# A change to a kernel

A Trainium2 kernel in raw Bass. Each change is traced through the code before it is run; then its result is given, and at the end why.

## The inputs

From the reference program:

~~~python
D_MODEL = 1024
BATCH = 1
SEQ = 256
DEPTH = 2
N_MEM = 256
HEAD_DIM = 64
EPS = 1e-6
MASK_VALUE = -1e9
LB_FLOOR = 1e-30
FOX_W = D_MODEL // 4
FOX_H = FOX_W // HEAD_DIM
FOX_BLOCK = 128
HG_W = D_MODEL // 4
HG_H = HG_W // HEAD_DIM
HG_K = HEAD_DIM
HG_V = HEAD_DIM
HG_CHUNK = 64
M2_W = D_MODEL // 2
M2_P = HEAD_DIM
M2_H = M2_W // M2_P
M2_G = 2
M2_N = 128
M2_CONV = 4
M2_CHUNK = 128
M2_CONV_CH = M2_W + 2 * M2_G * M2_N
D_MIX = FOX_W + HG_W + M2_W
IN_SPLITS = (FOX_W, FOX_W, FOX_W, FOX_H, HG_W, HG_W, HG_W, HG_W, M2_W, M2_CONV_CH, M2_H)
D_IN = 3 * FOX_W + FOX_H + 4 * HG_W + M2_W + M2_CONV_CH + M2_H
XA_H = 4
XA_D = D_MODEL // XA_H
D_FF = 128 * ((8 * D_MODEL // 3 + 127) // 128)
N_EXPERTS = 8
TOP_K = 2
MOE_BLOCK = 128
N_DENSE = (DEPTH + 1) // 2
N_MOE = DEPTH // 2
kernel_name = 'hybrid_fox_hgrn2_ssd_moe_trunk'
~~~

The reference program's inputs, by name, type and shape:

~~~text
x: float32 [1, 256, 1024]
mem: float32 [1, 256, 1024]
mix_norm_w: float32 [2, 1024]
w_in: float32 [2, 1024, 3340]
fox_f_bias: float32 [2, 4]
fox_norm_w: float32 [2, 256]
hg_lb_raw: float32 [2, 256]
hg_norm_w: float32 [2, 256]
m2_conv_w: float32 [2, 4, 1024]
m2_conv_b: float32 [2, 1024]
m2_dt_bias: float32 [2, 8]
m2_a_log: float32 [2, 8]
m2_d: float32 [2, 8]
m2_norm_w: float32 [2, 512]
w_out: float32 [2, 1024, 1024]
xa_norm_w: float32 [2, 1024]
xa_mem_norm_w: float32 [2, 1024]
xa_w_q: float32 [2, 1024, 1024]
xa_w_kv: float32 [2, 1024, 2048]
xa_w_o: float32 [2, 1024, 1024]
ffn_norm_w: float32 [2, 1024]
ffn_w1: float32 [1, 1024, 5632]
ffn_w2: float32 [1, 2816, 1024]
moe_router: float32 [1, 1024, 8]
moe_w1: float32 [1, 8, 1024, 5632]
moe_w2: float32 [1, 8, 2816, 1024]
final_norm_w: float32 [1024]
~~~

## The kernel

This version passes the check below. Parts that the changes do not touch are left out, as marked.

~~~python
from contextlib import ExitStack
import numpy as np
import concourse.bass as bass
from concourse import mybir
ALU = mybir.AluOpType
ACT = mybir.ActivationFunctionType
F32 = mybir.dt.float32
F32R = mybir.dt.float32r
U32 = mybir.dt.uint32
AX = mybir.AxisListType
P = 128
D = 1024
S = 256
NT = S // P
# ... lines 15 to 19 left out
DH = 64
FOX_H, HG_H, M2_H = 4, 4, 8
# ... lines 22 to 25 left out
NL = len(LEVELS) + 2
WIDE = (5, 6, 7)
MASKED = NL - 1 - len(WIDE)
# ... lines 29 to 32 left out
HRING = 3
# ... lines 34 to 38 left out
FFN_CHUNKS = W1_CHUNKS + W2_CHUNKS
# ... lines 40 to 86 left out
def build(nc, x, mem, par, con, lvl, lin_w, ffn_w, out):
    groups = []
    for layer in range(DEPTH):
# ... lines 90 to 95 left out
    def evac_count(g):
        return sum(by_dve(q) == by_dve(g) for q in groups[:GI[g] + 1] if q[0] != "w1")
    def chunk0(layer, name=None):
        base = layer * (LIN_CHUNKS + FFN_CHUNKS)
        return base + (LIN_CHUNKS if name is None else CIDX[name, 0])
# ... lines 101 to 106 left out
    with ExitStack() as ctx:
# ... lines 108 to 113 left out
        arena = sb("arena", [P, ARENA])
# ... lines 115 to 121 left out
        xn = sb("xn", [P, NT, D])
# ... lines 123 to 139 left out
        def carve(at, *shape):
            n = int(np.prod(shape))
            assert at + n <= ARENA, at + n
            v = arena[:, at:at + n]
            if len(shape) == 1:
                return v
            names = "abcd"[:len(shape)]
            return v.rearrange(f"p ({' '.join(names)}) -> p {' '.join(names)}",
                               **{c: s for c, s in zip(names[1:], shape[1:])})
        def const(name):
            return consts[:, CCOL[name][0]:CCOL[name][1]]
        def par_(name, layer=None):
            a, b = PCOL[name if layer is None else (name, layer)]
            return params[:, a:b]
# ... lines 154 to 156 left out
        zs = carve(1536, NT, 512)
        Qf = carve(2560, FOX_H, S)
        vtok = carve(3584, NT, 512)
# ... lines 160 to 166 left out
        ScO = carve(9760, HG_H, P)
# ... lines 168 to 170 left out
        he = carve(13344, 2 * S)
        hr = carve(13856, 2 * S)
        Dl = carve(13344, 2, 2 * S)
# ... lines 174 to 180 stand in the diff
        Wm = carve(9760, NT, 2, P)
        Km = carve(2560, 2, S)
        Qm = carve(3072, 2, S)
        ytmp = carve(3584, NT, 512)
# ... lines 185 to 199 left out
        xnh, xnl = (over(name, at, NT * D).rearrange("p (t d) -> p t d", t=NT)
# ... lines 201 to 211 left out
        X12, AX12, EX12, Z12, ZZ12, PO12, SP12, A12 = (
# ... lines 213 to 222 left out
        ssq = small_(20)
        rstd = small_(20)
# ... lines 225 to 238 left out
        pb = ctx.enter_context(nc.psum_tensor("pb", [P, 8, 512], F32))[:]
# ... lines 240 to 249 left out
        xn_ready = sem("xn_ready")
        xn_act = sem("xn_act")
# ... lines 252 to 260 left out
        lin_act = sem("lin_act")
# ... lines 262 to 289 left out
        hg_sel = sem("hg_sel")
        hg_wide = sem("hg_wide")
        hg_o = sem("hg_o")
        hg_ok = sem("hg_ok")
        m2_t = sem("m2_t")
        m2_xs = sem("m2_xs")
# ... lines 296 to 300 left out
        m2_neg = sem("m2_neg")
        m2_e = sem("m2_e")
        m2_m = sem("m2_m")
# ... lines 304 to 319 left out
        xn_hi = sem("xn_hi")
        xn_lo = sem("xn_lo")
# ... lines 322 to 351 left out
        def projected(eng, name, layer):
            eng.wait_ge(w_used, last_chunk(layer, name) + 1)
# ... lines 354 to 361 left out
        def tile_bank(what, t, b):
            return 4 + b if t == 0 else b if what == "ffn" else 2 + b
        def bank(name, layer):
            return 2 * (GI[name, layer] % 2)
# ... lines 366 to 406 left out
        def _(pool):
            pool.wait_ge(first_in, 32)
            roots = [0]
            def root(cols):
                pool.wait_ge(ss_ready, roots[0] + 1)
                roots[0] += 1
                ss, rs = (v.rearrange("p (t c) -> p t c", c=10)[:, :, cols] for v in (ssq, rstd))
# ... lines 414 to 421 left out
            def exponents(layer, lv):
# ... lines 423 to 443 left out
                nc.gpsimd.tensor_tensor(e[:, :, 1, 64:P], c[:, :, 1, 64:P],
                                        c[:, :, 1, 63:64].to_broadcast([P, 2, 64]), ALU.add).then_inc(pool_c, 1)
# ... lines 446 to 469 left out
        def _(act):
            split, squares = [0], [0]
            def split_to(n):
                while split[0] <= min(n, MOE0 - 1):
                    m = split[0]
                    act.wait_ge(slot_loaded[m % RING], 16 * (m // RING + 1))
                    if m >= HRING:
                        act.wait_ge(w_used, m - HRING + 1)
                    c = slice(0, width(m))
                    nc.scalar.activation(whi[:, m % HRING, c], raw[:, m % RING, c], ACT.Copy).then_inc(hi_ready, 1)
                    split[0] += 1
            def after(name, layer):
                split_to(last_chunk(layer, name) + HRING)
            def mean_square(src, by_dve=True):
# ... lines 484 to 486 left out
                nc.scalar.activation(sq[:, 1, :], src[:, 1, :], ACT.Square, scale=D ** -0.5,
                                     accum_out=ssq[:, 1:2]).then_inc(sq_act, 1)
            def square_tile(t, c=slice(0, D)):
                squares[0] += 1
                act.wait_ge(rows_ready, squares[0])
                nc.scalar.activation(xn[:, t, c], h[:, t, c], ACT.Square, scale=D ** -0.5,
# ... lines 493 to 501 stand in the diff
                    for i in range(2):
                        k = 2 * b + i
                        ins = nc.scalar.activation(dst[:, k, :], pb[:, turn_bank(no, b), i * S:(i + 1) * S], ACT.Copy,
                                                   scale=w[:, k:k + 1])
                    ins.then_inc(xT_hi, 1)
            def turn_out_tile(layer, what, w, t, parts=range(4)):
                for b in parts:
                    act.wait_ge(turned, turn_no(layer, what) + 4 * t + b + 1)
                    for i in range(2):
                        k = 2 * b + i
                        ins = nc.scalar.activation(xTh[:, k, t * P:(t + 1) * P],
                                                   pb[:, tile_bank(what, t, b), i * P:(i + 1) * P], ACT.Copy,
                                                   scale=w[:, k:k + 1])
                    ins.then_inc(xT_hi, 1)
            def take(name, layer, *ops):
                after(name, layer)
                projected(act, name, layer)
                b = bank(name, layer)
                for dst, a, z, func, scale, one in ops:
                    src = pb[:, b:b + 2, a:z] if one is None else pb[:, b + one, a:z]
                    ins = nc.scalar.activation(dst, src, func, scale=scale)
                ins.then_inc(lin_act, 1)
            def first_chunk(p, c):
                act.wait_ge(x_loaded[c], 16 * (1 + p * NE * FFN_CHUNKS // XRING))
                act.wait_ge(w_used, moe_chunk(p) + c - HRING + 1)
                nc.scalar.activation(whi[:, (MOE0 + c) % HRING, :], xraw_slots[c], ACT.Copy).then_inc(hi_ready, 1)
# ... lines 528 to 531 left out
            for layer in range(DEPTH):
                mix_w, gate0 = par_("mix_w", layer), chunk0(layer, PROJ[0][0])
                if layer == 0:
                    act.wait_ge(lbx_ready, 1)
                    nc.scalar.activation(lbe, lbe, ACT.Exp).then_inc(lbx_ready, 1)
# ... lines 537 to 542 left out
                else:
# ... lines 544 to 548 left out
                    act.wait_ge(w_used, chunk0(0) + FFN_CHUNKS)
# ... lines 550 to 555 left out
                if layer == 0:
                    act.wait_ge(tables_in, 32)
                    nc.scalar.activation(router_parts[:, :, 0, :], par_("router").rearrange("p (k e) -> p k e", e=NE),
                                         ACT.Copy).then_inc(router_split, 1)
# ... lines 560 to 605 left out
                nc.scalar.activation(Km, sums, ACT.Identity, scale=less, bias=even).then_inc(m2_rows, 1)
                def take_xbc(i):
# ... lines 608 to 613 left out
                    ins.then_inc(lin_act, 1)
                def last_tap(i):
                    cw, cb = par_("conv_w", layer), par_("conv_b", layer)
                    act.wait_ge(lin_act, evac_count((f"xbc{i}", layer)))
                    for c in range(4 * i, 4 * i + 4):
                        ins = nc.scalar.activation(xcv[:, c, :], xraw[:, c, 3:3 + S], ACT.Identity,
                                                   scale=cw[:, 4 * c + 3:4 * c + 4], bias=cb[:, c:c + 1])
# ... lines 621 to 626 left out
                def select_wide(lv):
                    act.wait_ge(hg_s, layer * NL + lv + 1)
                    act.wait_ge(hg_sel, layer * (MASKED + 1) + MASKED)
# ... lines 630 to 635 left out
                    ins.then_inc(hg_wide, 1)
                for lv in range(1, NL):
                    act.wait_ge(hg_d, layer * (NL - 1) + lv)
                    act.wait_ge(hg_qk, layer * NL + max(1, lv - 1))
                    nc.scalar.activation(El[:, (lv - 1) % 2, :], Dl[:, (lv - 1) % 2, :], ACT.Exp).then_inc(hg_x, 1)
                    if lv == 2:
                        take_xbc(1)
                    if lv == 3:
                        last_tap(1)
                    if lv - 2 in WIDE:
# ... lines 646 to 663 stand in the diff
                turn_out(turn_no(layer, "mixed"), xTh, par_("out_w", layer), range(2, 4))
                after("out0", layer)
                after("out1", layer)
                mean_square(h)
                split_to(chunk0(layer, "xv1") + HRING)
                turn_out(turn_no(layer, "xa"), xTh, par_("xa_w", layer))
                take("xv1", layer, (vX[:, :, 512:1024], 0, 512, ACT.Copy, 1.0, None))
                def queries(i, c):
                    act.wait_ge(w_used, last_chunk(layer, f"xq{i}") + c)
                    k = 4 * i + 2 * c
                    nc.scalar.activation(qX[:, k:k + 2, :].rearrange("p a s -> p (a s)"),
                                         pb[:, bank(f"xq{i}", layer) + c, :], ACT.Copy,
                                         scale=256 ** -0.5).then_inc(lin_act if c else q_half, 1)
# ... lines 677 to 683 left out
                def weights_turned(hd):
                    act.wait_ge(xa_pt, 4 * layer + hd + 1)
                    nc.scalar.activation(PTx[:, hd, :, :].rearrange("p m s -> p (m s)"), pb[:, 4 + hd, :],
                                         ACT.Copy).then_inc(xa_pta, 1)
                def outputs_hi(i):
                    act.wait_ge(xa_o, 4 * layer + 2 * i + 2)
                    nc.scalar.activation(xTh[:, 4 * i:4 * i + 4, :].rearrange("p (b a) s -> p b (a s)", a=2),
                                         pb[:, 4 + 2 * i:6 + 2 * i, :], ACT.Copy).then_inc(xa_oh, 1)
# ... lines 692 to 704 left out
                split_to(last_chunk(layer, "xq1") + 3)
                outputs_hi(0)
                outputs_hi(1)
                split_to(last_chunk(layer, "xo1") + 1)
                if layer == DEPTH - 1:
                    nc.scalar.activation(rank_before, const("before"), ACT.Copy)
                    nc.scalar.activation(rank_ones, const("ones"), ACT.Copy).then_inc(rank_tables, 1)
# ... lines 712 to 718 stand in the diff
                if layer == 0:
                    for j in range(NF // 2):
                        split_to(chunk0(0) + 2 * j + 1 + HRING)
                        act.wait_ge(w_used, chunk0(0) + 2 * j + 2)
                        b = 4 + 2 * (j % 2)
                        nc.scalar.activation(silu[:, j % 2, :, :], pb[:, b:b + 2, 0:S], ACT.Silu).then_inc(silu_ready, 1)
                        act.wait_ge(g_ready, j + 1)
                        nc.scalar.activation(hTh[:, 2 * j:2 * j + 2, :], gated[:, j % 2, :, :],
                                             ACT.Copy).then_inc(hT_hi, 1)
                    split_to(chunk0(0) + FFN_CHUNKS - 3 + HRING)
# ... lines 729 to 737 stand in the diff
            first_chunk(0, 2)
            act.wait_ge(rt_d, 1)
            nc.scalar.activation(ge, gd, ACT.Exp).then_inc(rt_e, 1)
            def experts(p):
                def gathered_hi(pair, phase, b=6):
                    w = par_("ffn_w", 1)
# ... lines 744 to 750 left out
                def outputs_hi(expert):
                    act.wait_ge(w_used, expert * FFN_CHUNKS + MOE0)
                    nc.scalar.activation(yh.rearrange("p (a c) -> p a c", a=2), pb[:, 2:4, :],
                                         ACT.Copy).then_inc(y_hi, 1)
                def selections_turned(pair):
                    act.wait_ge(selT_psum, pair + 1)
                    nc.scalar.activation(selT.rearrange("p e s -> p (e s)"), pb[:, 6, :],
                                         ACT.Copy).then_inc(selT_ready, 1)
                def two_experts(pair, last):
                    for e in range(2):
                        expert = pair * 2 + (e + p * NE)
                        done = [HRING]
                        def split_experts(m):
                            while done[0] <= m and not (last and e * FFN_CHUNKS + done[0] >= 2 * FFN_CHUNKS):
                                c = e * FFN_CHUNKS + done[0]
                                at = pair * (2 * FFN_CHUNKS) + (moe_chunk(p) + c)
                                act.wait_ge(x_loaded[c % XRING], pair * (2 * FFN_CHUNKS // XRING * 16) + 16 * (
                                    c // XRING + 1 + p * NE * FFN_CHUNKS // XRING))
                                act.wait_ge(w_used, at - HRING + 1)
                                nc.scalar.activation(whi[:, (MOE0 + c) % HRING, :], xraw_slots[c % XRING],
                                                     ACT.Copy).then_inc(hi_ready, 1)
                                done[0] += 1
                        outputs_hi(expert)
                        for j in range(NF // 2):
                            split_experts(2 * j + 1 + HRING)
                            act.wait_ge(w_used, expert * FFN_CHUNKS + (MOE0 + 2 * j + 2))
                            nc.scalar.activation(xsilu[:, j % 2, :], pb[:, j % 2, 0:S], ACT.Silu).then_inc(silu_ready, 1)
# ... lines 778 to 797 left out
                nc.scalar.activation(yh[:, 0:512], pb[:, 2, :], ACT.Copy).then_inc(last_hi, 1)
                act.wait_ge(w_used, (p + 1) * NE * FFN_CHUNKS + MOE0)
                nc.scalar.activation(yh[:, 512:D], pb[:, 3, :], ACT.Copy).then_inc(last_hi, 1)
                return more if p == 0 else None
            def hidden_hi(eng, j, expert):
                eng.wait_ge(hid_turned, expert * (NF // 2) + (j + 1))
                nc.scalar.activation(xhTh[:, 2 * j:2 * j + 2, :],
                                     pb[:, 4 + j % 2, 0:2 * P].rearrange("p (f s) -> p f s", f=2),
                                     ACT.Copy).then_inc(hT_hi, 1)
# ... lines 807 to 813 left out
        def _(pe):
            ident = const("ident")
            upto, after, before, ones = const("upto"), const("after"), const("before"), const("ones")
# ... lines 817 to 821 left out
            def turn(no, rows, parts=range(4)):
                pe.wait_ge(xn_ready, rows + 1)
                for b in parts:
                    for i in range(2):
                        k = 2 * b + i
                        for t in range(NT):
                            mm = nc.tensor.transpose(pb[:, turn_bank(no, b), i * S + t * P:i * S + (t + 1) * P],
                                                     xn[:, t, k * P:(k + 1) * P], ident)
                    mm.then_inc(turned, 1)
            def turn_tile(layer, what, t):
                for b in range(4):
                    if what == "mix" and t and b >= 2:
# ... lines 834 to 841 stand in the diff
                nc.tensor.matmul(o, lh, rh, start=first, stop=False)
                nc.tensor.matmul(o, lh, rl, start=False, stop=False)
                return nc.tensor.matmul(o, ll, rh, start=False, stop=last)
            def parts(n):
                return whi[:, n % HRING, 0:width(n)], wlo[:, n % RING, 0:width(n)]
            def columns_ready(layer, what, k, t=0):
                count = 2 * (k // 2) + 2 if what == "ffn" else 4 * t + k // 2 + 1
                pe.wait_ge(xT_lo, turn_no(layer, what) + count)
# ... lines 850 to 863 left out
            def project(name, layer, act_in, chunks=(0, 1), norm=None):
                g = GI[name, layer]
                prev = groups[g - 2]
                if 0 in chunks and g >= 2 and prev[0] != "w1":
                    pe.wait_ge(lin_dve if by_dve(prev) else lin_act, evac_count(prev))
                b = bank(name, layer)
                for c in chunks:
                    n = layer * (LIN_CHUNKS + FFN_CHUNKS) + CIDX[name, c]
                    pe.wait_ge(lo_ready, n + 1)
                    if PROJ[PIDX[name]][1] == "T":
                        w = [part.rearrange("p (k m) -> p k m", k=KT) for part in parts(n)]
                        for i in range(2):
                            for k in range(KT):
                                if norm and c == 0 and i == 0:
                                    columns_ready(layer, norm, k)
                                mm = split_product(pb[:, b + c, i * S:(i + 1) * S],
                                                   [part[:, k, i * P:(i + 1) * P] for part in w],
                                                   [part[:, k, :] for part in act_in], k == 0, k == KT - 1)
                    else:
                        w = [part.rearrange("p (k m) -> p k m", k=KT // 2) for part in parts(n)]
                        for t in range(NT):
                            for kk in range(KT // 2):
                                k = c * (KT // 2) + kk
                                if norm and t == 0:
                                    columns_ready(layer, norm, k)
                                mm = split_product(pb[:, b + t, 0:width(n) // (KT // 2)],
                                                   [part[:, k, t * P:(t + 1) * P] for part in act_in],
                                                   [part[:, kk, :] for part in w], k == 0, k == KT - 1)
                    mm.then_inc(w_used, 1)
            X, M = (xTh, xTl), (memTh, memTl)
            for layer in range(DEPTH):
# ... lines 895 to 897 left out
                else:
                    pe.wait_ge(xn_ready, rows_no(layer, "mix") + 1)
# ... lines 900 to 942 left out
                    nc.tensor.matmul(o[:, 0:P], Wm[:, 0, rnd, :], const("after"), start=True, stop=True)
                    mm = nc.tensor.matmul(o[:, P:S], Wm[:, 1, rnd, :], upto, start=True, stop=True)
                mm.then_inc(m2_c, 1)
                pe.wait_ge(lin_act, evac_count(("fv_hi", layer)))
# ... lines 947 to 959 left out
                for lv in range(NL):
                    n = layer * NL + lv
                    pe.wait_ge(hg_qk, n + 1)
                    if lv - 2 in WIDE:
                        pe.wait_ge(hg_wide, layer * len(WIDE) + lv - 2 - MASKED + 1)
                    elif lv >= 2:
                        pe.wait_ge(hg_sel, layer * (MASKED + 1) + lv - 1)
# ... lines 967 to 980 left out
                            mm = nc.tensor.matmul(pb[:, b + hd % 2, i * P:(i + 1) * P], K[r, o:o + P],
                                                  Q[r, o + P:o + 2 * P], start=True, stop=True)
                    mm.then_inc(hg_s, 1)
# ... lines 984 to 1000 stand in the diff
                        nc.tensor.matmul(pb[:, 4 + i, 0:2 * P], Km[r, rnd, 0:P], Qm[r, rnd, :], start=True, stop=True)
                    for i in range(4):
                        r = slice(32 * i, 32 * i + 32)
# ... lines 1004 to 1012 stand in the diff
                    B, C = xcv[:, 4 + g, :], xcv[:, 6 + g, :]
                    nc.tensor.matmul(pb[:, 4 + g, 0:S], B[:, 0:P], C, start=True, stop=True)
                    nc.tensor.matmul(pb[:, 4 + g, S:S + P], B[:, P:S], C[:, P:S], start=True, stop=True)
                for t in range(NT):
# ... lines 1017 to 1037 stand in the diff
                project("out0", layer, X, (1,), norm="mixed")
                project("out1", layer, X, (1,))
                project("xv1", layer, M)
                turn(turn_no(layer, "xa"), rows_no(layer, "xa"))
                project("xq0", layer, X, norm="xa")
                project("xq1", layer, X, (0,))
                def attend(hd):
                    if hd % 2:
                        pe.wait_ge(lin_act, evac_count((f"xq{hd // 2}", layer)))
# ... lines 1047 to 1090 left out
                pe.wait_ge(xn_act, layer + 1)
                turn_tile(layer, "ffn", 0)
                pe.wait_ge(xn_ready, rows_no(layer, "ffn") + 1)
# ... lines 1094 to 1284 left out
        def _(dve):
            chain, split = [0], [0]
            V = nc.vector
            def link(ins):
                chain[0] += 1
                ins.then_inc(dve_c, 1)
                dve.wait_ge(dve_c, chain[0])
            def split_to(n):
                while split[0] <= min(n, MOE0 - 1):
                    m = split[0]
                    dve.wait_ge(hi_ready, m + 1)
                    c = slice(0, width(m))
                    V.tensor_tensor(wlo[:, m % RING, c], raw[:, m % RING, c], whi[:, m % HRING, c].bitcast(F32),
                                    ALU.subtract).then_inc(lo_ready, 1)
                    split[0] += 1
            def after(name, layer):
                split_to(last_chunk(layer, name) + HRING)
            norms, squares = [0], [0]
            def root():
                norms[0] += 1
                dve.wait_ge(rs_ready, norms[0])
            def rstd_of(src):
# ... lines 1307 to 1310 left out
                V.tensor_scalar(ssq[:, 0:NT], ssq[:, 0:NT], EPS, None, ALU.add).then_inc(ss_ready, 1)
            def normalise(src):
# ... lines 1313 to 1316 left out
                ins.then_inc(xn_ready, 1)
# ... lines 1318 to 1326 left out
            def turn_out_tile(layer, what, w, t, parts=range(4)):
                for b in parts:
                    dve.wait_ge(xT_hi, turn_no(layer, what) + 4 * t + b + 1)
                    for i in range(2):
                        k = 2 * b + i
                        c = slice(t * P, (t + 1) * P)
                        ins = V.scalar_tensor_tensor(out=xTl[:, k, c],
                                                     in0=pb[:, tile_bank(what, t, b), i * P:(i + 1) * P],
                                                     scalar=w[:, k:k + 1], in1=xTh[:, k, c].bitcast(F32),
                                                     op0=ALU.mult, op1=ALU.subtract)
                    ins.then_inc(xT_lo, 1)
            def square_tile1(c, at):
                link(V.scalar_tensor_tensor(out=xn[:, 1, c], in0=h[:, 1, c], scalar=1.0 / D, in1=h[:, 1, c],
                                            op0=ALU.mult, op1=ALU.mult, accum_out=ssq[:, at:at + 1]))
# ... lines 1341 to 1349 stand in the diff
                dve.wait_ge(hi_ready, moe_chunk(p) + c + 1)
                V.tensor_tensor(xlo_slots[c], xraw_slots[c], whi[:, (MOE0 + c) % HRING, :].bitcast(F32),
                                ALU.subtract).then_inc(lo_ready, 1)
            def add_rows(name, layer, half):
                projected(dve, name, layer)
                b = bank(name, layer)
# ... lines 1356 to 1370 left out
            ins.then_inc(xn_ready, 1)
            for layer in range(DEPTH):
                mix_w, gate0 = par_("mix_w", layer), chunk0(layer, PROJ[0][0])
                if layer == 0:
# ... lines 1375 to 1385 left out
                    V.tensor_tensor(lb[:, 0:2], lbe[:, 0:2], lbe[:, 0:2], ALU.subtract)
                    link(V.tensor_tensor(lb[:, 2:4], lbe[:, 0:2], lbe[:, 2:4], ALU.add))
                    link(V.tensor_tensor(lb[:, 2:4], lb[:, 2:4], lbe[:, 0:2], ALU.subtract))
                    V.tensor_scalar(lb1m, lb, -1.0, 1.0, ALU.mult, ALU.add)
                    link(V.tensor_scalar(lbfl, lb, FLOOR, None, ALU.max))
                else:
                    turn_out_tile(layer, "mix", mix_w, 0, range(2))
                    split_to(gate0 + 1)
# ... lines 1394 to 1400 stand in the diff
                normalise(memrows)
                if layer == 0:
                    dve.wait_ge(tables_in, 32)
                    dve.wait_ge(router_split, 1)
                    V.tensor_tensor(router_parts[:, :, 1, :], par_("router").rearrange("p (k e) -> p k e", e=NE),
                                    router_parts[:, :, 0, :].bitcast(F32), ALU.subtract).then_inc(router_split, 1)
# ... lines 1407 to 1411 left out
                dve.wait_ge(lin_act, evac_count(("gate_small", layer)))
# ... lines 1413 to 1421 left out
                def convolve(half):
                    after(f"xbc{half}", layer)
                    dve.wait_ge(lin_act, evac_count((f"xbc{half}", layer)))
# ... lines 1425 to 1477 left out
                V.memset(ScT, 0.0).then_inc(hg_qk, 1)
# ... lines 1479 to 1482 left out
                for t in range(NT):
                    at = Wm[:, t, :, :].rearrange("p r (i x) -> p r i x", x=32)[:, :, :, 0:2]
# ... lines 1485 to 1491 left out
                V.tensor_tensor_scan(hc, const("restart"), hl, 0.0, ALU.mult, ALU.add).then_inc(hg_scan, 1)
# ... lines 1493 to 1513 left out
                def select(lv):
# ... lines 1515 to 1519 left out
                    if lv == NL - 1:
                        V.tensor_copy(ScO.rearrange("p (b h) q -> p b (h q)", b=2),
                                      pb[:, b:b + 2, 0:2 * P]).then_inc(hg_sel, 1)
                    else:
                        if n:
                            dve.wait_ge(hg_sel, n)
                        V.copy_predicated(ScT, lmask[:, lv, :].unsqueeze(1).to_broadcast([P, 8, P]),
                                          pb[:, b:b + 2, :].rearrange("p b (i q) -> p (b i) q", q=P)
                                          ).then_inc(hg_sel, 1)
                for lv in range(1, NL):
                    operands(lv)
                    if lv == 3:
                        convolve(1)
                    if lv - 1 < MASKED:
# ... lines 1534 to 1581 stand in the diff
                link(V.tensor_tensor(om, om, zs, ALU.mult))
                link(V.tensor_tensor(sqh, om, om, ALU.mult))
                link(V.tensor_reduce(ss[:, :, 8:10], sqh.rearrange("p t (h d) -> p t h d", d=256), AX.X, ALU.add))
                V.tensor_scalar(ss[:, :, 8:10], ss[:, :, 8:10], 1.0 / 256, EPS, ALU.mult, ALU.add).then_inc(ss_ready, 1)
                turn_out(turn_no(layer, "mixed"), xTh, xTl, par_("out_w", layer), range(2))
                root()
                for t in range(NT):
                    a = xn[:, t, 512:1024].rearrange("p (h d) -> p h d", d=256)
                    ins = V.tensor_tensor(a, a, bc(rs[:, t, 8:10], 256), ALU.mult)
                ins.then_inc(xn_ready, 1)
# ... lines 1592 to 1598 left out
                dve.wait_ge(lin_dve, evac_count(("out1", layer)))
# ... lines 1600 to 1609 left out
                def softmax_scale(hd):
# ... lines 1611 to 1613 left out
                    V.tensor_tensor(Px[:, c, :], Px[:, c, :], bc(rinv[:, c], S), ALU.mult).then_inc(xa_pn, 1)
# ... lines 1615 to 1617 left out
                def outputs_lo(i):
                    dve.wait_ge(xa_oh, 2 * layer + i + 1)
                    V.tensor_tensor(xTl[:, 4 * i:4 * i + 4, :].rearrange("p (b a) s -> p b (a s)", a=2),
                                    pb[:, 4 + 2 * i:6 + 2 * i, :],
                                    xTh[:, 4 * i:4 * i + 4, :].rearrange("p (b a) s -> p b (a s)", a=2).bitcast(F32),
                                    ALU.subtract).then_inc(xa_ol, 1)
# ... lines 1624 to 1653 left out
                dve.wait_ge(lin_dve, evac_count(("xo0", layer)))
                square_tile1(slice(0, 512), 2)
                squares_of_tile()
                V.tensor_scalar(ssq[:, 0:1], ssq[:, 0:1], EPS, None, ALU.add).then_inc(ss_ready, 1)
                norms[0] += 1
                projected(dve, "xo1", layer)
                add_tile(1, 1).then_inc(lin_dve, 1)
                dve.wait_ge(lin_dve, evac_count(("xo1", layer)))
                square_tile1(slice(512, D), 3)
# ... lines 1663 to 1669 stand in the diff
                        turn_out_tile(layer, "ffn", par_("ffn_w", layer), 0, (b + 1,))
                after("xo1", layer)
                if layer == 0:
                    for j in range(NF // 2):
                        split_to(chunk0(0) + 2 * j + 1 + HRING)
# ... lines 1675 to 1680 left out
                        V.tensor_tensor(hTl[:, 2 * j:2 * j + 2, :], gated[:, j % 2, :, :],
                                        hTh[:, 2 * j:2 * j + 2, :].bitcast(F32), ALU.subtract).then_inc(hT_lo, 1)
                    split_to(chunk0(0) + FFN_CHUNKS - 3 + HRING)
                    def add_tile(t):
                        hh = h[:, t, :].rearrange("p (n c) -> p n c", c=512)
                        return V.tensor_tensor(hh, hh, pb[:, 2 * t:2 * t + 2, :], ALU.add)
                    dve.wait_ge(tile0_done, 2)
# ... lines 1688 to 1699 stand in the diff
            for t in range(NT):
                link(V.max(top8[:, t, :], lg[:, t, :]))
                link(V.max_index(idx8[:, t, :].bitcast(U32), top8[:, t, :], lg[:, t, :]))
                ins = V.tensor_copy(idxf[:, t, :], idx8[:, t, :].bitcast(U32))
            link(ins)
            iota8 = const("iota")[:, 0:NE]
# ... lines 1706 to 1712 left out
            V.tensor_tensor(gd, top8[:, :, 1], top8[:, :, 0], ALU.subtract).then_inc(rt_d, 1)
# ... lines 1714 to 1752 left out
            def experts(p):
                def outputs_lo(count):
                    dve.wait_ge(y_hi, count + 1)
                    V.tensor_tensor(yl.rearrange("p (a c) -> p a c", a=2), pb[:, 2:4, :],
                                    yh.rearrange("p (a c) -> p a c", a=2).bitcast(F32),
                                    ALU.subtract).then_inc(y_lo, 1)
# ... lines 1759 to 1840 left out
def kernel(**inputs):
# ... lines 1842 to 1849 left out
    for l in range(DEPTH):
        heads = np.concatenate([a["fox_norm_w"][l], a["hg_norm_w"][l], a["m2_norm_w"][l]])
# ... lines 1852 to 1901 left out
~~~

## The check

Each version is built for the chip and then run in the instruction-level simulator with its race detector on. The run must end, and the outputs must be finite and agree with the reference within bounds. A version can fail by a data race, a semaphore race, a deadlock, NaN or inf, wrong values, a read of memory that it has not written, or a refusal by the build. The simulator fills memory that was never written with NaN and refuses most reads of bytes that still belong to an earlier tile.

## Change 1, to the kernel above

~~~diff
--- before.py
+++ after.py
@@ -174,7 +174,7 @@
         Ql = carve(14368, 2, 2 * S)
         Kl = carve(15392, 2, 2 * S)
         ScT = carve(16416, FOX_H * NT, P)
-        Mm = carve(8736, M2_H, 3 * P)
+        Mm = [carve(at, 4, 3 * P) for at in (14368, 8736)]
         CBs = carve(11808, 2, 3 * P)
         xs = carve(12576, NT, 512)
         xcd = carve(4608, NT, 512)
@@ -493,9 +493,9 @@
                                      accum_out=ssq[:, t:t + 1]).then_inc(sq_act, 1)
             act.wait_ge(x_in, 16)
             mean_square(h, False)
-            def normalise_tile(t, root):
+            def scaled_unit(t, root):
                 act.wait_ge(rs_ready, root)
-                nc.scalar.activation(xn[:, t, :], h[:, t, :], ACT.Copy, scale=rstd[:, t:t + 1]).then_inc(xn_act, 1)
+                nc.scalar.activation(xn[:, t, 0:P], const("ident"), ACT.Copy, scale=rstd[:, t:t + 1]).then_inc(xn_act, 1)
             def turn_out(no, dst, w, parts=range(4)):
                 for b in parts:
                     act.wait_ge(turned, no + b + 1)
@@ -646,18 +646,21 @@
                         select_wide(lv - 2)
                 select_wide(NL - 2)
                 split_to(chunk0(layer, "z") + HRING)
+                projected(act, "z", layer)
+                b = bank("z", layer)
+                nc.scalar.activation(zs, pb[:, b:b + 2, 0:512], ACT.Silu).then_inc(lin_act, 1)
                 act.wait_ge(conv_ready, layer + 1)
                 nc.scalar.activation(xcv, xcv, ACT.Silu).then_inc(xcv_ready, 1)
-                take("z", layer, (zs, 0, 512, ACT.Silu, 1.0, None))
+                after("z", layer)
                 def decays(r):
                     act.wait_ge(m2_neg, 2 * layer + r + 1)
-                    nc.scalar.activation(Mm[:, 4 * r:4 * r + 4, :], pb[:, 4:8, 0:3 * P], ACT.Exp).then_inc(m2_e, 1)
+                    nc.scalar.activation(Mm[r], pb[:, 4:8, 0:3 * P], ACT.Exp).then_inc(m2_e, 1)
                 decays(0)
                 take("xk0", layer, (tiles(kX[:, 0:4, :]), 0, 512, ACT.Copy, 1.0, None))
                 act.wait_ge(m2_t, layer + 1)
                 nc.scalar.activation(xs, pb[:, 6:8, :], ACT.Copy).then_inc(m2_xs, 1)
+                decays(1)
                 split_to(chunk0(layer, "xk1") + HRING)
-                decays(1)
                 take("xk1", layer, (tiles(kX[:, 4:8, :]), 0, 512, ACT.Copy, 1.0, None))
                 turn_out(turn_no(layer, "mixed"), xTh, par_("out_w", layer), range(2))
                 take("xv0", layer, (vX[:, :, 0:512], 0, 512, ACT.Copy, 1.0, None))
@@ -712,7 +715,7 @@
                     first_chunk(0, 0)
                 square_tile(0)
                 split_to(last_chunk(layer, "xo1") + 2)
-                normalise_tile(0, 8 * layer + 6)
+                scaled_unit(0, 8 * layer + 6)
                 for t in range(NT):
                     turn_out_tile(layer, "ffn", par_("ffn_w", layer), t)
                 after("xo1", layer)
@@ -729,9 +732,7 @@
             for t in range(NT):
                 if t:
                     act.wait_ge(xn_ready, rows_no(1, "ffn") + 1)
-                else:
-                    act.wait_ge(xn_act, 2)
-                nc.scalar.activation(xnh[:, t, :], xn[:, t, :], ACT.Copy).then_inc(xn_hi, 1)
+                nc.scalar.activation(xnh[:, t, :], h[:, t, :], ACT.Copy, scale=rstd[:, t:t + 1]).then_inc(xn_hi, 1)
             act.wait_ge(rt_cols, 1)
             nc.scalar.activation(lgT[0:2 * NE, :], pb[0:2 * NE, 0, 0:S], ACT.Copy).then_inc(rt_copied, 1)
             first_chunk(0, 1)
@@ -834,8 +835,8 @@
                         pe.wait_ge(xT_lo, turn_no(layer, what) + b - 1)
                     for i in range(2):
                         k = 2 * b + i
-                        mm = nc.tensor.transpose(pb[:, tile_bank(what, t, b), i * P:(i + 1) * P],
-                                                 xn[:, t, k * P:(k + 1) * P], ident)
+                        mm = nc.tensor.matmul(pb[:, tile_bank(what, t, b), i * P:(i + 1) * P],
+                                              h[:, t, k * P:(k + 1) * P], xn[:, t, 0:P], start=True, stop=True)
                     mm.then_inc(turned, 1)
             def split_product(o, lhs, rhs, first, last):
                 (lh, ll), (rh, rl) = lhs, rhs
@@ -984,17 +985,6 @@
                     if lv in (1, 3):
                         project("z", layer, X, ((lv - 1) // 2,))
                 project("xk0", layer, M, (0,))
-                pe.wait_ge(hg_sel, (layer + 1) * (MASKED + 1))
-                pe.wait_ge(hg_wide, (layer + 1) * len(WIDE))
-                for hd in range(HG_H):
-                    v = vtok[:, :, 256 + hd * DH:256 + (hd + 1) * DH]
-                    at = 4 * (hd % 2) + 2 * (hd // 2)
-                    o = pb[:, 7, :].rearrange("p (t h d) -> p t h d", t=NT, h=HG_H)
-                    nc.tensor.matmul(o[:, 0, hd, :], ScT[:, at, :], v[:, 0, :], start=True, stop=True)
-                    nc.tensor.matmul(o[:, 1, hd, :], ScO[:, at // 2, :], v[:, 0, :], start=True, stop=False)
-                    mm = nc.tensor.matmul(o[:, 1, hd, :], ScT[:, at + 1, :], v[:, 1, :], start=False, stop=True)
-                mm.then_inc(hg_o, 1)
-                project("xk0", layer, M, (1,))
                 def segments(rnd):
                     for i in range(4):
                         r = slice(32 * i, 32 * i + 32)
@@ -1004,9 +994,19 @@
                         mm = nc.tensor.matmul(pb[:, 4 + i, 2 * P:3 * P], Km[r, rnd, P:S], Qm[r, rnd, P:S], start=True,
                                               stop=True)
                     mm.then_inc(m2_seg, 1)
-                pe.wait_ge(hg_ok, layer + 1)
+                pe.wait_ge(hg_sel, (layer + 1) * (MASKED + 1))
+                pe.wait_ge(hg_wide, (layer + 1) * len(WIDE))
                 segments(0)
-                project("xk1", layer, M, (0,))
+                pe.wait_ge(lin_act, evac_count(("z", layer)))
+                for hd in range(HG_H):
+                    v = vtok[:, :, 256 + hd * DH:256 + (hd + 1) * DH]
+                    at = 4 * (hd % 2) + 2 * (hd // 2)
+                    o = pb[:, bank("z", layer) + 1, :].rearrange("p (t h d) -> p t h d", t=NT, h=HG_H)
+                    nc.tensor.matmul(o[:, 0, hd, :], ScT[:, at, :], v[:, 0, :], start=True, stop=True)
+                    nc.tensor.matmul(o[:, 1, hd, :], ScO[:, at // 2, :], v[:, 0, :], start=True, stop=False)
+                    mm = nc.tensor.matmul(o[:, 1, hd, :], ScT[:, at + 1, :], v[:, 1, :], start=False, stop=True)
+                mm.then_inc(hg_o, 1)
+                project("xk0", layer, M, (1,))
                 pe.wait_ge(xcv_ready, layer + 1)
                 pe.wait_ge(m2_e, 2 * layer + 1)
                 for g in range(2):
@@ -1017,21 +1017,22 @@
                     for c in range(4):
                         mm = nc.tensor.transpose(pb[:, 6 + t, c * P:(c + 1) * P], xcv[:, c, t * P:(t + 1) * P], ident)
                 mm.then_inc(m2_t, 1)
-                project("xk1", layer, M, (1,))
+                project("xk1", layer, M, (0,))
                 pe.wait_ge(m2_cb, layer + 1)
                 pe.wait_ge(m2_xs, layer + 1)
                 segments(1)
-                project("xv0", layer, M, (0,))
+                pe.wait_ge(hg_ok, layer + 1)
+                project("xk1", layer, M, (1,))
                 pe.wait_ge(m2_m, 2 * layer + 2)
                 for hd in range(M2_H):
-                    xh = xcd[:, :, hd * DH:(hd + 1) * DH]
+                    xh, m = xcd[:, :, hd * DH:(hd + 1) * DH], Mm[hd // 4][:, hd % 4, :]
                     o = slice(hd * DH, (hd + 1) * DH)
-                    nc.tensor.matmul(pb[:, 4, o], Mm[:, hd, 0:P], xh[:, 0, :], start=True, stop=True)
-                    nc.tensor.matmul(pb[:, 5, o], Mm[:, hd, P:2 * P], xh[:, 0, :], start=True, stop=False)
-                    mm = nc.tensor.matmul(pb[:, 5, o], Mm[:, hd, 2 * P:3 * P], xh[:, 1, :], start=False, stop=True)
+                    nc.tensor.matmul(pb[:, 4, o], m[:, 0:P], xh[:, 0, :], start=True, stop=True)
+                    nc.tensor.matmul(pb[:, 5, o], m[:, P:2 * P], xh[:, 0, :], start=True, stop=False)
+                    mm = nc.tensor.matmul(pb[:, 5, o], m[:, 2 * P:3 * P], xh[:, 1, :], start=False, stop=True)
                 mm.then_inc(m2_y, 1)
                 turn(turn_no(layer, "mixed"), rows_no(layer, "heads"), range(2))
-                project("xv0", layer, M, (1,))
+                project("xv0", layer, M)
                 project("out0", layer, X, (0,), norm="mixed")
                 turn(turn_no(layer, "mixed"), rows_no(layer, "m2"), range(2, 4))
                 project("out1", layer, X, (0,))
@@ -1341,9 +1342,9 @@
             def squares_of_tile():
                 squares[0] += 1
                 dve.wait_ge(sq_act, squares[0])
-            def normalise_tile(t):
+            def scaled_unit(t):
                 root()
-                V.tensor_scalar(xn[:, t, :], h[:, t, :], rstd[:, t:t + 1], None, ALU.mult).then_inc(xn_ready, 1)
+                V.tensor_scalar(xn[:, t, 0:P], const("ident"), rstd[:, t:t + 1], None, ALU.mult).then_inc(xn_ready, 1)
             def bc(ap, n):
                 return ap.unsqueeze(2).to_broadcast([P, ap.shape[1], n])
             def first_chunk(p, c):
@@ -1394,7 +1395,7 @@
                     squares_of_tile()
                     V.tensor_scalar(ssq[:, 1:2], ssq[:, 1:2], EPS, None, ALU.add).then_inc(ss_ready, 1)
                     turn_out_tile(layer, "mix", mix_w, 0, range(2, 4))
-                    normalise_tile(1)
+                    scaled_unit(1)
                     turn_out_tile(layer, "mix", mix_w, 1)
                 split_to(gate0 + HRING)
                 dve.wait_ge(mem_in, 16 * (layer + 1))
@@ -1534,48 +1535,49 @@
                         select(lv - 1)
                 select(NL - 1)
                 split_to(chunk0(layer, "z") + HRING)
-                dve.wait_ge(hg_o, layer + 1)
-                V.tensor_copy(xn[:, :, 256:512], pb[:, 7, :].rearrange("p (t c) -> p t c", t=NT)).then_inc(hg_ok, 1)
-                ss = ssq.rearrange("p (t c) -> p t c", c=10)
-                rs = rstd.rearrange("p (t c) -> p t c", c=10)
-                heads = xn[:, :, 0:512]
                 def nonpositive(rnd):
                     dve.wait_ge(m2_seg, 2 * layer + rnd + 1)
                     own = pb[:, 4:8, 0:3 * P].rearrange("p b (i s) -> p b i s", i=3)[:, :, 0:3:2, :]
                     V.tensor_scalar(own, own, 0.0, None, ALU.min).then_inc(m2_neg, 1)
+                nonpositive(0)
+                dve.wait_ge(hg_o, layer + 1)
+                V.tensor_copy(xn[:, :, 256:512], pb[:, bank("z", layer) + 1, :].rearrange("p (t c) -> p t c", t=NT)
+                              ).then_inc(hg_ok, 1)
+                ss = ssq.rearrange("p (t c) -> p t c", c=10)
+                rs = rstd.rearrange("p (t c) -> p t c", c=10)
+                heads = xn[:, :, 0:512]
                 after("z", layer)
                 dve.wait_ge(hg_ok, layer + 1)
                 link(V.tensor_tensor(sqh, heads, heads, ALU.mult))
                 link(V.tensor_reduce(ss[:, :, 0:8], sqh.rearrange("p t (h d) -> p t h d", d=DH), AX.X, ALU.add))
                 V.tensor_scalar(ss[:, :, 0:8], ss[:, :, 0:8], 1.0 / DH, EPS, ALU.mult, ALU.add).then_inc(ss_ready, 1)
-                nonpositive(0)
-                after("xk0", layer)
                 dve.wait_ge(m2_t, layer + 1)
                 V.tensor_tensor(CBs, pb[:, 4:6, 0:3 * P], const("m2mask").unsqueeze(1).to_broadcast([P, 2, 3 * P]),
                                 ALU.mult).then_inc(m2_cb, 1)
+                def by_heads(ap, t):
+                    return ap[:, t, :].rearrange("p (h d) -> p h d", d=DH)
+                def decayed(rnd):
+                    dve.wait_ge(m2_e, 2 * layer + rnd + 1)
+                    V.tensor_tensor(Mm[rnd], Mm[rnd], CBs[:, rnd, :].unsqueeze(1).to_broadcast([P, 4, 3 * P]),
+                                    ALU.mult).then_inc(m2_m, 1)
                 dve.wait_ge(m2_xs, layer + 1)
                 for t in range(NT):
-                    tokens = xs[:, t, :].rearrange("p (h d) -> p h d", d=DH)
-                    V.tensor_tensor(xcd[:, t, :].rearrange("p (h d) -> p h d", d=DH), tokens, bc(SP12[:, t, 4:12], DH),
-                                    ALU.mult)
-                    V.tensor_tensor(ytmp[:, t, :].rearrange("p (h d) -> p h d", d=DH), tokens,
-                                    bc(par_("m2_d", layer), DH), ALU.mult)
-                def decayed(rnd):
-                    dve.wait_ge(m2_e, 2 * layer + rnd + 1)
-                    m = Mm[:, 4 * rnd:4 * rnd + 4, :]
-                    V.tensor_tensor(m, m, CBs[:, rnd, :].unsqueeze(1).to_broadcast([P, 4, 3 * P]),
-                                    ALU.mult).then_inc(m2_m, 1)
+                    V.tensor_tensor(by_heads(xcd, t), by_heads(xs, t), bc(SP12[:, t, 4:12], DH), ALU.mult)
+                after("xk0", layer)
                 dve.wait_ge(m2_cb, layer + 1)
                 decayed(0)
+                nonpositive(1)
+                split_to(chunk0(layer, "xk1") + HRING)
+                decayed(1)
                 root()
                 for t in range(NT):
                     a = xn[:, t, 0:512].rearrange("p (h d) -> p h d", d=DH)
                     ins = V.tensor_tensor(a, a, bc(rs[:, t, 0:8], DH), ALU.mult)
                 link(ins)
                 V.tensor_tensor(xn[:, :, 256:512], xn[:, :, 256:512], gate, ALU.mult).then_inc(xn_ready, 1)
-                split_to(chunk0(layer, "xk1") + HRING)
-                nonpositive(1)
-                decayed(1)
+                for t in range(NT):
+                    ins = V.tensor_tensor(by_heads(ytmp, t), by_heads(xs, t), bc(par_("m2_d", layer), DH), ALU.mult)
+                link(ins)
                 dve.wait_ge(m2_y, layer + 1)
                 om = xn[:, :, 512:1024]
                 link(V.tensor_tensor(om, ytmp, pb[:, 4:6, :], ALU.add))
@@ -1663,7 +1665,7 @@
                 V.scalar_tensor_tensor(out=ssq[:, 1:2], in0=ssq[:, 2:3], scalar=EPS, in1=ssq[:, 3:4], op0=ALU.add,
                                        op1=ALU.add).then_inc(ss_ready, 1)
                 turn_out_tile(layer, "ffn", par_("ffn_w", layer), 0, range(1))
-                normalise_tile(1)
+                scaled_unit(1)
                 for b in range(4):
                     turn_out_tile(layer, "ffn", par_("ffn_w", layer), 1, (b,))
                     if b < 3:
@@ -1688,12 +1690,13 @@
                     add_tile(0).then_inc(rows_ready, 1)
                     squares_of_tile()
                     V.tensor_scalar(ssq[:, 0:1], ssq[:, 0:1], EPS, None, ALU.add).then_inc(ss_ready, 1)
-                    normalise_tile(0)
+                    scaled_unit(0)
                     dve.wait_ge(w_used, chunk0(0) + FFN_CHUNKS)
                     add_tile(1).then_inc(rows_ready, 1)
             def rows_lo(t):
                 dve.wait_ge(xn_hi, t + 1)
-                V.tensor_tensor(xnl[:, t, :], xn[:, t, :], xnh[:, t, :].bitcast(F32), ALU.subtract).then_inc(xn_lo, 1)
+                V.scalar_tensor_tensor(out=xnl[:, t, :], in0=h[:, t, :], scalar=rstd[:, t:t + 1],
+                                       in1=xnh[:, t, :].bitcast(F32), op0=ALU.mult, op1=ALU.subtract).then_inc(xn_lo, 1)
             rows_lo(0)
             dve.wait_ge(rt_lg, 1)
             link(V.tensor_copy(lg, pb[:, 4, 0:NT * NE].rearrange("p (t e) -> p t e", e=NE)))
~~~

### Trace

**Step 1. The hunks.**
- `Mm`: one tile at 8736 becomes `Mm[0]` at 14368 and `Mm[1]` at 8736.
- ACT `scaled_unit` writes `xn[:, t, 0:P]` from the identity.
- ACT mixer: z Silu before the `conv_ready` wait; `decays(1)` before a `split_to`.
- ACT ffn: renamed call. ACT `xnh`: from `h` and `rstd`; the `xn_act` wait is gone.
- PE `turn_tile`: transpose of `xn` becomes a matmul of `h` by `xn[:, t, 0:P]`.
- PE mixer: hg_o moves from bank 7 to `bank("z")+1`, after `segments(0)`; the xk and xv0 chunks shift.
- DVE: `scaled_unit`; `nonpositive`, `decayed`, `ytmp`, splits and `root` reordered; `rows_lo` from `h`.

**Step 2. Extents of `Mm`.** Each part is 4·384 = 1536 words. `Mm[0]` is 14368..15904, over `Ql` (14368..15392) and half of `Kl` (15392..16416). `ScT` starts at 16416, so it is clear. `Mm[1]` is 8736..10272, over `ScO` and `Wm` (9760..10272). `CBs` starts at 11808.

Can `decays(0)` overwrite `Ql`/`Kl` while PE reads them? It waits `m2_neg`, which follows `m2_seg`. `segments(0)` follows every `hg_s` matmul on PE, and the Trainium skill's TensorE page says matmuls start and complete in program order. Can `decays(1)` overwrite `ScO`? It needs `segments(1)`, issued after the hg_o matmuls. Both are ordered. Buffers carved in omitted lines (`sqh`, `kX`, `vX`) cannot be placed from the print.

**Step 3. hg_o's bank.** ACT reads z from `pb[:, b:b+2, 0:512]` and increments `lin_act`; PE has `pe.wait_ge(lin_act, evac_count(("z", layer)))` before writing bank b+1. Between them xk0 uses the other pair, since `bank` alternates. xk1 returns to z's pair. Its split into `(0,)` and `(1,)`, and the flat write of `kX`, fit layout "T", where chunk c writes only `b + c`; the layout table itself is left out. Chunk 0 takes bank b while hg_o sits in b+1. Chunk 1 comes after `pe.wait_ge(hg_ok, layer + 1)`, that is after DVE's copy. In hg_o each `start=False` directly follows its own `start=True` columns, so cleared bits harm no open group.

**Step 4. Banks 4..7.** `segments(0)` waits for `hg_sel` (layer+1)(MASKED+1) and all `hg_wide`, so every score bank has been read. CB (4, 5) and the transposes (6, 7) come after `m2_e`, hence after both DVE's minimum and ACT's Exp. `segments(1)` waits `m2_cb` and `m2_xs`, the readers of those four. The y matmuls wait `m2_m` 2, which follows `m2_e` 2. No collision is left open.

**Step 5. Deadlock, with z's first chunk numbered 0:** z 0–1, xk0 2–3, xk1 4–5, xv0 6–7.
- ACT splits through 3, Silu, `after("z")` through 4 (needs `w_used` 2, z done).
- DVE splits through 3, then waits `m2_seg`. PE's xk0 chunk 2 has its split, and `segments(0)` runs. DVE gives `m2_neg` 1.
- PE hg_o needs only z's evacuation, which precedes ACT's `decays(0)`. PE then runs chunk 3.
- DVE copies hg_o and splits 4. ACT `decays(0)` gives `m2_e` 1, and `take("xk0")` splits through 6 (`w_used` 4, chunk 3 done).
- PE does CB, transposes, chunk 4, then waits `m2_cb` and `m2_xs`; both depend only on `m2_t` and on work already released.
- `segments(1)`; then chunk 5 needs lo split 5, given by DVE's `after("xk0")` ahead of `nonpositive(1)`.
- DVE `nonpositive(1)` → ACT `decays(1)` → ACT splits 7 (`w_used` 5) → DVE splits 7 → `decayed(1)` → PE y matmuls.
- DVE `root` and `xn_ready` release PE's turn; xv0 then needs splits 6 and 7, both done, and xk0's evacuation, done.
The out0 split on DVE falls in omitted lines 1592–1598. The printed cycle closes nowhere.

**Step 6. DVE data.** `ytmp` (3584..4608) covers `vtok`, read by hg_o; DVE waits `hg_o` long before. `xcd` is written before `decayed(0)` and reaches PE through `m2_m` 2 on the in-order DVE queue. The final `link(ins)` covers the two `ytmp` writes before `om` reads them. `xs` is now read later than before; the printed ACT writes after it go to `kX`, `xTh` and `vX`, whose places are not shown. `rs` is still read after `root()`, one root per `ss_ready`, in the same order.

**Step 7. Early z Silu.** Does writing `zs` (1536..2560) before `conv_ready` hit a live buffer? Printed neighbours begin at 2560 (`Qf`). Whether an earlier tenant exists is in omitted lines, so nothing is charged. The `lin_act` increment keeps its place: after xbc1's, before xk0's.

**Step 8. The matmul transpose.** out[m, n] = Σp h[p, k·P+m]·diag[p, n] = h[n, k·P+m]·rstd[n], the transposed normalised row. Operands are 128×128 in SBUF and output is 128 columns in PSUM. All of `xn[:, t, 0:P]` is written.

Who orders `h` for PE? For ffn tile 0, PE waits `xn_act`; ACT got there through `rs_ready`, which follows `ss_ready`, issued after tile 0's rows and squares. For tile 1, DVE's own additions precede `scaled_unit(1)` and `xn_ready`. Later additions to `h` wait on later PE counts (`tile0_done`, `w_used`), after these reads. The squares' junk output in `xn[:, t]` is followed by `root()` before `scaled_unit`, so it cannot erase the diagonal.

**Step 9. The router's rows.** `xnh` for t=0 needs `rstd[:, 0:1]`: ACT itself waited `rs_ready` in `scaled_unit(0, …)`. For t=1 it waits `xn_ready`, which follows DVE's `root()`. `xnl` computes h·rstd − xnh, so the two parts sum to the normalised row. A `[P, 1]` scale with Copy, and a `scalar_tensor_tensor` with `[P, 1]` scalar, match each engine's stated operands. The dropped `xn_act` wait was on ACT's own increment; PE's wait keeps its count. Does a leftover reader expect full normalised `xn`? `normalise(memrows)` rewrites it all, and no printed reader remains.

**Step 10. Weighing.** No printed line shows a fault. The riskiest new access is `Mm[0]` over `Ql`/`Kl`, closed by `act.wait_ge(m2_neg, 2 * layer + r + 1)` through `segments(0)`. Next is hg_o beside xk1, closed by `pe.wait_ge(hg_ok, layer + 1)`. What remains is an unseen buffer sharing 14368..15904, `xs` or `zs`, which could appear as a race or as wrong values. The forecast is that the version passes.

Verdict before the run: it passes the check (chance of passing: 79 in 100).

### Result

The version passed the check.

## Why change 1 passed

A near version failed with a data race:

~~~text
RaceCondition: Single-core race (core 0)
WRITE(arena) without proper synchronization with prior op READ(arena) which is PE instruction #741, but this WRITE is only synchronized with PE instructions through #739.
Prior Instruction I-4908 :  PE Matmult out=[dt.float32@pb_set+768:[[4096, 128], [1, 64]]] in=[dt.float32@arena_set+3840:[[17600, 128], [1, 64]], dt.float32@arena_set+9760:[[17600, 128], [1, 128]]] start_tensor_calc=True stop_tensor_calc=False tile_size=(128, 128) tile_position=(0, 0) 
[cut]
~~~

From that version to this one:

~~~diff
--- before.py
+++ after.py
@@ -175,5 +175,5 @@
         Kl = carve(15392, 2, 2 * S)
         ScT = carve(16416, FOX_H * NT, P)
-        Mm = carve(8736, M2_H, 3 * P)
+        Mm = [carve(at, 4, 3 * P) for at in (14368, 8736)]
         CBs = carve(11808, 2, 3 * P)
         xs = carve(12576, NT, 512)
@@ -655,5 +655,5 @@
                 def decays(r):
                     act.wait_ge(m2_neg, 2 * layer + r + 1)
-                    nc.scalar.activation(Mm[:, 4 * r:4 * r + 4, :], pb[:, 4:8, 0:3 * P], ACT.Exp).then_inc(m2_e, 1)
+                    nc.scalar.activation(Mm[r], pb[:, 4:8, 0:3 * P], ACT.Exp).then_inc(m2_e, 1)
                 decays(0)
                 take("xk0", layer, (tiles(kX[:, 0:4, :]), 0, 512, ACT.Copy, 1.0, None))
@@ -1026,9 +1026,9 @@
                 pe.wait_ge(m2_m, 2 * layer + 2)
                 for hd in range(M2_H):
-                    xh = xcd[:, :, hd * DH:(hd + 1) * DH]
+                    xh, m = xcd[:, :, hd * DH:(hd + 1) * DH], Mm[hd // 4][:, hd % 4, :]
                     o = slice(hd * DH, (hd + 1) * DH)
-                    nc.tensor.matmul(pb[:, 4, o], Mm[:, hd, 0:P], xh[:, 0, :], start=True, stop=True)
-                    nc.tensor.matmul(pb[:, 5, o], Mm[:, hd, P:2 * P], xh[:, 0, :], start=True, stop=False)
-                    mm = nc.tensor.matmul(pb[:, 5, o], Mm[:, hd, 2 * P:3 * P], xh[:, 1, :], start=False, stop=True)
+                    nc.tensor.matmul(pb[:, 4, o], m[:, 0:P], xh[:, 0, :], start=True, stop=True)
+                    nc.tensor.matmul(pb[:, 5, o], m[:, P:2 * P], xh[:, 0, :], start=True, stop=False)
+                    mm = nc.tensor.matmul(pb[:, 5, o], m[:, 2 * P:3 * P], xh[:, 1, :], start=False, stop=True)
                 mm.then_inc(m2_y, 1)
                 turn(turn_no(layer, "mixed"), rows_no(layer, "heads"), range(2))
@@ -1559,6 +1559,5 @@
                 def decayed(rnd):
                     dve.wait_ge(m2_e, 2 * layer + rnd + 1)
-                    m = Mm[:, 4 * rnd:4 * rnd + 4, :]
-                    V.tensor_tensor(m, m, CBs[:, rnd, :].unsqueeze(1).to_broadcast([P, 4, 3 * P]),
+                    V.tensor_tensor(Mm[rnd], Mm[rnd], CBs[:, rnd, :].unsqueeze(1).to_broadcast([P, 4, 3 * P]),
                                     ALU.mult).then_inc(m2_m, 1)
                 dve.wait_ge(m2_xs, layer + 1)
~~~

The weak place is `ScO` at words 9760 to 10272. Change 1 issues `segments(0)` before the matmuls that read `ScO`. `decays(0)` waits only on `m2_neg`, which follows `m2_seg` from `segments(0)`, so nothing orders it after those reads.

In the near version `Mm = carve(8736, M2_H, 3 * P)` made the first half, `Mm[:, 4 * r:4 * r + 4, :]` with r = 0, span 8736 to 10272, over all of `ScO`. The message names a matmul reading arena+9760 and writing pb+768, which is `ScO` for head 0 in bank 1. It is #741, while the write is ordered only through #739, likely the last matmul of `segments(0)`. The writer is not printed; it is likely the Exp of `decays(0)`.

Here `for at in (14368, 8736)` puts the first half at 14368 to 15904, over `Ql` and half of `Kl`. Their score matmuls come before `segments(0)` on PE, and the TensorE page has matmuls complete in program order. The half over `ScO` is written by `decays(1)`, behind `segments(1)`, issued after the `ScO` reads.

The starting kernel had the same overlap. There the `ScO` matmuls and `pe.wait_ge(hg_ok, layer + 1)` stood before `segments(0)`.

The trace in hindsight. Step 2 decided it: it placed both halves and tied the one over `ScO` to `segments(1)`, which is exactly what separates this version from the near one. Step 10 ranked the `Ql`/`Kl` overlap first, and its closing line is sound.

Step 6 is false at "the printed ACT writes after it go to `kX`, `xTh` and `vX`": `decays(1)` also writes `Mm[1]`, and the splits write `whi`. `Mm[1]` ends at 10272, below `xs` at 12576, so that write does no harm; the place of `whi` is not printed.

Step 3 (layout table), step 5 (the out0 split), step 6 (places of `kX`, `vX`) and step 7 (earlier tenants of `zs`) rested on left-out lines. The pass settles these doubts for the simulator; the chip was not run.

To carry over. When matmuls are moved behind the group whose semaphore releases another engine's write, compare that write's word range with every operand the moved matmuls still read. If they overlap, check that the written half is released by a group issued after those reads.
